# Scheduling of the interleaved adaLN modulation stream against its consumers in the fused two-layer DiT kernel

A Trainium2 kernel in Tile, reviewed for correctness before it was run.

## The reference

~~~python
import jax, jax.numpy as jnp
from jax import lax
import numpy as np
D_MODEL = 2048
BATCH = 1
SEQ = 256
DEPTH = 2
GRID_W = 64
CTX_LEN = 256
NA_HEADS = 8
HEAD_DIM = 128
NA_WIDTH = NA_HEADS * HEAD_DIM
CONV_CH = D_MODEL - NA_WIDTH
CONV_K = 3
WIN_ROWS = 8
WIN_COLS = 16
EVEN_IN = 3 * NA_WIDTH + 3 * CONV_CH
EVEN_SPLITS = (NA_WIDTH, 2 * NA_WIDTH, 3 * NA_WIDTH, 3 * NA_WIDTH + CONV_CH, 3 * NA_WIDTH + 2 * CONV_CH)
CHUNK = 128
SG_WIDTH = D_MODEL
SG_GROUPS = 16
SG_GROUP_DIM = SG_WIDTH // SG_GROUPS
FFN_HIDDEN = ((8 * D_MODEL // 3 + 255) // 256) * 256
EPS = 1e-6
NEG_INF = -1e30
kernel_name = "hybrid_natten_shortconv_gmlp_dit"
def rmsnorm(x, g):
    xf = x.astype(jnp.float32)
    y = xf * lax.rsqrt(jnp.mean(xf * xf, axis=-1, keepdims=True) + EPS)
    return (y * g.astype(jnp.float32)).astype(x.dtype)
def layernorm(x, g, b):
    xf = x.astype(jnp.float32)
    mu = jnp.mean(xf, axis=-1, keepdims=True)
    var = jnp.mean(jnp.square(xf - mu), axis=-1, keepdims=True)
    y = (xf - mu) * lax.rsqrt(var + EPS)
    return (y * g.astype(jnp.float32) + b.astype(jnp.float32)).astype(x.dtype)
def ada_mods(cond, w, b):
    m = jax.nn.silu(cond) @ w + b
    return jnp.split(m[:, None, :], 6, axis=-1)
def modulate(h, shift, scale):
    return h * (1.0 + scale) + shift
def heads(t):
    b, l, _ = t.shape
    return t.reshape(b, l, NA_HEADS, HEAD_DIM).transpose(0, 2, 1, 3)
def merge_heads(t):
    b, h, l, d = t.shape
    return t.transpose(0, 2, 1, 3).reshape(b, l, h * d)
def neighbourhood_attention(q, k, v, k_ctx, v_ctx, rpb, rows):
    b, h, s, d = q.shape
    kr = min(WIN_ROWS, rows)
    r = jnp.arange(rows)
    row_start = jnp.clip(r - kr // 2, 0, rows - kr)
    row_idx = row_start[:, None] + jnp.arange(kr)[None, :]
    col = jnp.arange(GRID_W)
    col_start = jnp.clip(col - WIN_COLS // 2, 0, GRID_W - WIN_COLS)
    col_mask = (col[None, :] >= col_start[:, None]) & (col[None, :] < col_start[:, None] + WIN_COLS)
    mask = jnp.tile(col_mask, (1, kr))
    qg = q.reshape(b, h, rows, GRID_W, d)
    kg = k.reshape(b, h, rows, GRID_W, d)[:, :, row_idx].reshape(b, h, rows, kr * GRID_W, d)
    vg = v.reshape(b, h, rows, GRID_W, d)[:, :, row_idx].reshape(b, h, rows, kr * GRID_W, d)
    dr = row_idx - r[:, None] + (WIN_ROWS - 1)
    dc = jnp.clip(col[None, :] - col[:, None], -(WIN_COLS - 1), WIN_COLS - 1) + (WIN_COLS - 1)
    bias = rpb[:, dr[:, None, :, None], dc[None, :, None, :]]
    bias = bias.reshape(h, rows, GRID_W, kr * GRID_W).astype(jnp.float32)
    scale = d ** -0.5
    s_loc = jnp.einsum('bhrqd,bhrkd->bhrqk', qg, kg).astype(jnp.float32) * scale + bias
    s_loc = jnp.where(mask, s_loc, NEG_INF)
    s_ctx = jnp.einsum('bhrqd,bhld->bhrql', qg, k_ctx).astype(jnp.float32) * scale
    p = jax.nn.softmax(jnp.concatenate([s_loc, s_ctx], axis=-1), axis=-1).astype(v.dtype)
    p_loc, p_ctx = p[..., :kr * GRID_W], p[..., kr * GRID_W:]
    out = (jnp.einsum('bhrqk,bhrkd->bhrqd', p_loc, vg)
           + jnp.einsum('bhrql,bhld->bhrqd', p_ctx, v_ctx))
    return out.reshape(b, h, s, d)
def context_attention(q, k, v):
    s = jnp.einsum('bhqd,bhkd->bhqk', q, k).astype(jnp.float32) * (q.shape[-1] ** -0.5)
    p = jax.nn.softmax(s, axis=-1).astype(v.dtype)
    return jnp.einsum('bhqk,bhkd->bhqd', p, v)
def short_gated_conv(u, gate_b, gate_c, w_conv):
    z = gate_c * u
    zp = jnp.pad(z, ((0, 0), (1, 1), (0, 0)))
    y = zp[:, :-2] * w_conv[0] + zp[:, 1:-1] * w_conv[1] + zp[:, 2:] * w_conv[2]
    return gate_b * y
def even_mixer(hx, hc, w_in, w_out, rpb, w_conv, rows, ctx_out):
    qx, kx, vx, bx, cx, ux = jnp.split(hx @ w_in, EVEN_SPLITS, axis=-1)
    if ctx_out:
        qc, kc, vc, bc, cc, uc = jnp.split(hc @ w_in, EVEN_SPLITS, axis=-1)
    else:
        kc, vc = jnp.split(hc @ w_in[:, NA_WIDTH:3 * NA_WIDTH], 2, axis=-1)
    kc_h, vc_h = heads(kc), heads(vc)
    attn_x = neighbourhood_attention(heads(qx), heads(kx), heads(vx), kc_h, vc_h, rpb, rows)
    mix_x = jnp.concatenate([merge_heads(attn_x), short_gated_conv(ux, bx, cx, w_conv)], axis=-1) @ w_out
    if not ctx_out:
        return mix_x, None
    attn_c = context_attention(heads(qc), kc_h, vc_h)
    mix_c = jnp.concatenate([merge_heads(attn_c), short_gated_conv(uc, bc, cc, w_conv)], axis=-1) @ w_out
    return mix_x, mix_c
def odd_mixer(h, w_in, w_out, ln_g, ln_b, w_s, b_s):
    z = jax.nn.gelu(h @ w_in)
    u, v = jnp.split(z, 2, axis=-1)
    v = layernorm(v, ln_g, ln_b)
    b, l, _ = v.shape
    n = l // CHUNK
    vg = v.reshape(b, n, CHUNK, SG_GROUPS, SG_GROUP_DIM)
    mixed = jnp.einsum('gts,bnsgc->bntgc', w_s, vg) + b_s.T[None, None, :, :, None]
    return (u * mixed.reshape(b, l, SG_WIDTH)) @ w_out
def swiglu(h, w_gate, w_up, w_down):
    return (jax.nn.silu(h @ w_gate) * (h @ w_up)) @ w_down
def setup_inputs(seed: int = 0) -> dict:
    key = jax.random.key(seed)
    ks = jax.random.split(key, 24)
    n_even = (DEPTH + 1) // 2
    n_odd = DEPTH // 2
    f32 = jnp.float32
    def nrm(k, shape, scale):
        return jax.random.normal(k, shape, f32) * scale
    return {
        "x": nrm(ks[0], (BATCH, SEQ, D_MODEL), 1.0),
        "c": nrm(ks[1], (BATCH, D_MODEL), 1.0),
        "ctx": nrm(ks[2], (BATCH, CTX_LEN, D_MODEL), 1.0),
        "c_ctx": nrm(ks[3], (D_MODEL,), 1.0),
        "ada_w": nrm(ks[4], (DEPTH, D_MODEL, 6 * D_MODEL), 0.5 * D_MODEL ** -0.5),
        "ada_b": nrm(ks[5], (DEPTH, 6 * D_MODEL), 0.02),
        "norm_mix_g": 1.0 + nrm(ks[6], (DEPTH, D_MODEL), 0.02),
        "norm_ffn_g": 1.0 + nrm(ks[7], (DEPTH, D_MODEL), 0.02),
        "ffn_w_gate": nrm(ks[8], (DEPTH, D_MODEL, FFN_HIDDEN), D_MODEL ** -0.5),
        "ffn_w_up": nrm(ks[9], (DEPTH, D_MODEL, FFN_HIDDEN), D_MODEL ** -0.5),
        "ffn_w_down": nrm(ks[10], (DEPTH, FFN_HIDDEN, D_MODEL), FFN_HIDDEN ** -0.5),
        "even_w_in": nrm(ks[11], (n_even, D_MODEL, EVEN_IN), D_MODEL ** -0.5),
        "even_w_out": nrm(ks[12], (n_even, NA_WIDTH + CONV_CH, D_MODEL), (NA_WIDTH + CONV_CH) ** -0.5),
        "rpb": nrm(ks[13], (n_even, NA_HEADS, 2 * WIN_ROWS - 1, 2 * WIN_COLS - 1), 0.1),
        "conv_w": nrm(ks[14], (n_even, CONV_K, CONV_CH), CONV_K ** -0.5),
        "odd_w_in": nrm(ks[15], (n_odd, D_MODEL, 2 * SG_WIDTH), D_MODEL ** -0.5),
        "odd_w_out": nrm(ks[16], (n_odd, SG_WIDTH, D_MODEL), SG_WIDTH ** -0.5),
        "sg_ln_g": 1.0 + nrm(ks[17], (n_odd, SG_WIDTH), 0.02),
        "sg_ln_b": nrm(ks[18], (n_odd, SG_WIDTH), 0.02),
        "sg_w": nrm(ks[19], (n_odd, SG_GROUPS, CHUNK, CHUNK), CHUNK ** -0.5),
        "sg_b": 1.0 + nrm(ks[20], (n_odd, SG_GROUPS, CHUNK), 0.02),
        "final_norm_g": 1.0 + nrm(ks[21], (D_MODEL,), 0.02),
    }
def reference(x, c, ctx, c_ctx, ada_w, ada_b, norm_mix_g, norm_ffn_g, ffn_w_gate, ffn_w_up,
              ffn_w_down, even_w_in, even_w_out, rpb, conv_w, odd_w_in, odd_w_out,
              sg_ln_g, sg_ln_b, sg_w, sg_b, final_norm_g):
    rows = x.shape[1] // GRID_W
    for i in range(DEPTH):
        j = i // 2
        ctx_needed = any(l % 2 == 0 for l in range(i + 1, DEPTH))
        sh_x, sc_x, g_x, shf_x, scf_x, gf_x = ada_mods(c, ada_w[i], ada_b[i])
        sh_c, sc_c, g_c, shf_c, scf_c, gf_c = ada_mods(c_ctx[None], ada_w[i], ada_b[i])
        hx = modulate(rmsnorm(x, norm_mix_g[i]), sh_x, sc_x)
        need_hc = (i % 2 == 0) or ctx_needed
        hc = modulate(rmsnorm(ctx, norm_mix_g[i]), sh_c, sc_c) if need_hc else None
        if i % 2 == 0:
            mix_x, mix_c = even_mixer(hx, hc, even_w_in[j], even_w_out[j], rpb[j], conv_w[j],
                                      rows, ctx_needed)
        else:
            mix_x = odd_mixer(hx, odd_w_in[j], odd_w_out[j], sg_ln_g[j], sg_ln_b[j], sg_w[j], sg_b[j])
            mix_c = (odd_mixer(hc, odd_w_in[j], odd_w_out[j], sg_ln_g[j], sg_ln_b[j], sg_w[j], sg_b[j])
                     if ctx_needed else None)
        x = x + g_x * mix_x
        hx = modulate(rmsnorm(x, norm_ffn_g[i]), shf_x, scf_x)
        x = x + gf_x * swiglu(hx, ffn_w_gate[i], ffn_w_up[i], ffn_w_down[i])
        if ctx_needed:
            ctx = ctx + g_c * mix_c
            hc = modulate(rmsnorm(ctx, norm_ffn_g[i]), shf_c, scf_c)
            ctx = ctx + gf_c * swiglu(hc, ffn_w_gate[i], ffn_w_up[i], ffn_w_down[i])
    return rmsnorm(x, final_norm_g)
_first_inputs = setup_inputs
def setup_inputs(seed=0):
    import zlib
    import numpy as np
    out = dict(_first_inputs(seed))
    spreads = {}
    factors = {'norm_mix_g': 4.555,
     'norm_ffn_g': 22.014,
     'rpb': 64.0,
     'sg_ln_g': 64.0,
     'sg_ln_b': 64.0,
     'sg_b': 64.0,
     'final_norm_g': 7.391}
    for name, (base, spread) in spreads.items():
        noise = np.random.default_rng([zlib.crc32(name.encode()), seed]).standard_normal(out[name].shape)
        drawn = base * np.exp(spread * noise) if base else spread * noise
        out[name] = __import__('jax').numpy.asarray(drawn.astype(out[name].dtype))
    for name, factor in factors.items():
        out[name] = (out[name] * factor).astype(out[name].dtype)
    return out
_narrow_inputs = setup_inputs
def setup_inputs(seed=0):
    out = dict(_narrow_inputs(seed))
    wider = {'sg_ln_g': 6.27, 'sg_ln_b': 6.39, 'sg_b': 6.42, 'final_norm_g': 3.02}
    for name, times in wider.items():
        mean = out[name].mean()
        out[name] = (mean + times * (out[name] - mean)).astype(out[name].dtype)
    return out
_drawn_inputs = setup_inputs
def setup_inputs(seed=0):
    import zlib
    import numpy as np
    out = dict(_drawn_inputs(seed))
    spreads = {}
    factors = {}
    for name, (base, spread) in spreads.items():
        noise = np.random.default_rng([zlib.crc32(name.encode()), seed]).standard_normal(out[name].shape)
        drawn = base * np.exp(spread * noise) if base else spread * noise
        out[name] = __import__('jax').numpy.asarray(drawn.astype(out[name].dtype))
    for name, factor in factors.items():
        out[name] = (out[name] * factor).astype(out[name].dtype)
    return out
~~~

## The kernel before

This version read memory that it had not written, or went out of bounds:

~~~text
RuntimeError: Attempt to read data for sbuf tensor A_0_ffn_129 (id: 14) accessed memory that's uninitialized
~~~

~~~python
from contextlib import ExitStack
import concourse.bass as bass
import concourse.tile as tile
from concourse import mybir
from concourse.masks import make_identity
from concourse._compat import with_exitstack
F32 = mybir.dt.float32
F32R = mybir.dt.float32r
AF = mybir.ActivationFunctionType
ALU = mybir.AluOpType
AX = mybir.AxisListType
PSUM = bass.MemoryType.PSUM
P = 128
D = 2048
KT = 16
TOK = 256
HEADS = 8
GRID = 64
ROWS = 4
KR = 4
RPB_R, RPB_C = 15, 31
HID = 5632
HT = HID // P
NB_H = HID // 512
EPS = 1e-6
NEG = -1e30
C_C, C_CTX, C_ADAB, C_GMIX, C_GFFN, C_CONV, C_SGB = 0, 16, 32, 224, 256, 288, 312
NCOL = 328
LAG = 3
AHEAD = 1
@with_exitstack
def tile_backbone(
    ctx: ExitStack,
    tc: tile.TileContext,
    cols: bass.AP,
    xT: bass.AP,
    cT: bass.AP,
    x: bass.AP,
    ada_first: bass.AP,
    ada_rest0: bass.AP,
    ada_rest1: bass.AP,
    ada_b: bass.AP,
    w_k0: bass.AP,
    w_v: bass.AP,
    w_k1: bass.AP,
    w_q: bass.AP,
    w_b: bass.AP,
    w_c: bass.AP,
    w_u: bass.AP,
    w_out0: bass.AP,
    rpb: bass.AP,
    w_gate: bass.AP,
    w_up: bass.AP,
    w_down: bass.AP,
    w_odd_in: bass.AP,
    w_out1: bass.AP,
    sg_ln_g: bass.AP,
    sg_ln_b: bass.AP,
    sg_wT: bass.AP,
    fin_g: bass.AP,
    out: bass.AP,
):
    nc = tc.nc
    const = ctx.enter_context(tc.tile_pool(name="const", bufs=1))
    big = ctx.enter_context(tc.tile_pool(name="big", bufs=6))
    rawp = ctx.enter_context(tc.tile_pool(name="rawp", bufs=5))
    hip = ctx.enter_context(tc.tile_pool(name="hip", bufs=5))
    lop = ctx.enter_context(tc.tile_pool(name="lop", bufs=5))
    adap = ctx.enter_context(tc.tile_pool(name="adap", bufs=3))
    accp = ctx.enter_context(tc.tile_pool(name="accp", bufs=2))
    rowp = ctx.enter_context(tc.tile_pool(name="rowp", bufs=4))
    stg = ctx.enter_context(tc.tile_pool(name="stg", bufs=10))
    tiny = ctx.enter_context(tc.tile_pool(name="tiny", bufs=5))
    mmp = ctx.enter_context(tc.tile_pool(name="mmp", bufs=4, space=PSUM))
    tpp = ctx.enter_context(tc.tile_pool(name="tpp", bufs=3, space=PSUM))
    scp = ctx.enter_context(tc.tile_pool(name="scp", bufs=1, space=PSUM))
    def big_f32(name):
        return big.tile([P, 4096], F32, tag="big", name=name)
    def big_r(name):
        return big.tile([P, 4096], F32R, tag="big", name=name).rearrange(
            "p (s k t) -> p s k t", s=2, k=8)
    def stage(name, dt=F32):
        return stg.tile([P, 512], dt, tag="stg", name=name)
    def mm_tile(name):
        return mmp.tile([P, 512], F32, tag="mm", name=name)
    def tp_tile(name):
        return tpp.tile([P, 512], F32, tag="tp", name=name)
    def sc_tile(name):
        return scp.tile([P, 512], F32, tag="sc", name=name)
    colt = const.tile([P, NCOL], F32, name="colt")
    nc.sync.dma_start(colt, cols)
    ident = const.tile([P, P], F32, name="ident")
    make_identity(nc, ident)
    ones = const.tile([P, P], F32, name="ones")
    nc.vector.memset(ones, 1.0)
    mhalf = const.tile([P, 4], F32, name="mhalf")
    nc.vector.memset(mhalf, -0.5)
    cpad = const.tile([P, KT, 32], F32, name="cpad")
    nc.gpsimd.memset(cpad, 0.0)
    s_c = const.tile([P, KT], F32, name="s_c")
    sel = const.tile([P, 2], F32, name="sel")
    idv = ident.rearrange("p (g c) -> p g c", c=32)
    nc.vector.tensor_reduce(out=sel, in_=idv[:, :, 0:2].rearrange("p g c -> p c g"),
                            axis=AX.X, op=ALU.add)
    mask = const.tile([P, GRID], F32, name="mask")
    nc.gpsimd.memset(mask, 0.0)
    for half in range(2):
        m = mask[64 * half:64 * half + 64]
        nc.gpsimd.affine_select(out=m[:, 0:48], in_=m[:, 0:48], compare_op=ALU.is_ge, fill=NEG,
                                base=-55, pattern=[[1, 48]], channel_multiplier=1)
        nc.gpsimd.affine_select(out=m[:, 16:64], in_=m[:, 16:64], compare_op=ALU.is_ge, fill=NEG,
                                base=70 - 16, pattern=[[-1, 48]], channel_multiplier=-1)
    nc.scalar.activation(cpad[:, :, 0:1], colt[:, C_C:C_C + 16].unsqueeze(2), AF.Silu)
    nc.scalar.activation(cpad[:, :, 1:2], colt[:, C_CTX:C_CTX + 16].unsqueeze(2), AF.Silu)
    nc.vector.tensor_copy(s_c, cpad[:, :, 0])
    def adab(l, sec, kt=0, n=16):
        o = C_ADAB + 96 * l + 16 * sec + kt
        return colt[:, o:o + n]
    def split(dst_hi, dst_lo, src):
        nc.scalar.activation(dst_hi, src, AF.Copy)
        nc.vector.tensor_tensor(out=dst_lo, in0=src, in1=dst_hi.bitcast(F32), op=ALU.subtract)
    def load_w(src):
        raw = rawp.tile([P, 1024], F32, tag="raw", name="raw")
        nc.sync.dma_start(raw, src)
        hi = hip.tile([P, 1024], F32R, tag="hi", name="hi")
        lo = lop.tile([P, 1024], F32R, tag="lo", name="lo")
        split(hi, lo, raw)
        return hi, lo
    def mm3(ps, lh, ll, rh, rl, first, last):
        nc.tensor.matmul(ps, lh, rh, start=first, stop=False)
        nc.tensor.matmul(ps, lh, rl, start=False, stop=False)
        nc.tensor.matmul(ps, ll, rh, start=False, stop=last)
    def rstd(dst, ssq, scale):
        n = dst.shape[1]
        v = tiny.tile([P, n], F32, tag="v%d" % n, name="v")
        nc.vector.tensor_scalar(v, ssq, scale, EPS, op0=ALU.mult, op1=ALU.add)
        nc.gpsimd.tensor_tensor(out=dst, in0=v, in1=mhalf[:, 0:n], op=ALU.pow)
    A = {}
    SH = {}
    GROW = {}
    for l in range(2):
        for part in ("mix", "ffn"):
            A[l, part] = const.tile([P, KT], F32, name="A_%d_%s" % (l, part))
            SH[l, part] = const.tile([P, KT], F32, name="SH_%d_%s" % (l, part))
    def gcol(l, part):
        o = (C_GMIX if part == "mix" else C_GFFN) + 16 * l
        return colt[:, o:o + 16]
    ada_plan = [(0, 2), (0, 3), (0, 4), (0, 5), (1, 0), (1, 1), (1, 3), (1, 4), (1, 2), (1, 5)]
    def ada_gen():
        for l, sec in ada_plan:
            for nb in range(4):
                src = ada_rest0[sec - 2, nb] if l == 0 else ada_rest1[sec, nb]
                acc = accp.tile([P, 512], F32, tag="acc", name="acc")
                for kc in range(8):
                    raw = adap.tile([P, 2, 512], F32, tag="ada", name="adaw")
                    nc.sync.dma_start(raw, src[kc])
                    for j in range(2):
                        kt = 2 * kc + j
                        if kt == 0:
                            nc.vector.tensor_scalar(acc, raw[:, j], s_c[:, 0:1], None, op0=ALU.mult)
                        else:
                            nc.vector.scalar_tensor_tensor(
                                out=acc, in0=raw[:, j], scalar=s_c[:, kt:kt + 1], in1=acc,
                                op0=ALU.mult, op1=ALU.add)
                    if kc < 7:
                        yield
                if sec in (2, 5):
                    row = rowp.tile([P, 512], F32, tag="row", name="row")
                    ab = stage("ab")
                    o = sec * D + nb * 512
                    nc.gpsimd.dma_start(ab, ada_b[l, o:o + 512].partition_broadcast(P))
                    nc.gpsimd.partition_all_reduce(row, acc, channels=P, reduce_op=bass.bass_isa.ReduceOp.add)
                    nc.gpsimd.tensor_tensor(out=row, in0=row, in1=ab, op=ALU.add)
                    GROW[l, sec, nb] = row
                else:
                    ps = sc_tile("adac")
                    for j in range(4):
                        nc.tensor.matmul(ps[:, j:j + 1], acc[:, 128 * j:128 * j + 128], ones[:, 0:1],
                                         start=True, stop=True)
                    part = "mix" if sec < 2 else "ffn"
                    k4 = slice(4 * nb, 4 * nb + 4)
                    if sec in (0, 3):
                        nc.vector.tensor_tensor(out=SH[l, part][:, k4], in0=ps[:, 0:4],
                                                in1=adab(l, sec)[:, k4], op=ALU.add)
                    else:
                        t4 = tiny.tile([P, 4], F32, tag="t4", name="t4")
                        nc.vector.tensor_tensor(out=t4, in0=ps[:, 0:4],
                                                in1=adab(l, sec)[:, k4], op=ALU.add)
                        nc.vector.scalar_tensor_tensor(out=A[l, part][:, k4], in0=t4, scalar=1.0,
                                                       in1=gcol(l, part)[:, k4],
                                                       op0=ALU.add, op1=ALU.mult)
                yield
    ada_it = ada_gen()
    ada_state = {"clock": 0.0, "done": 0}
    ADA_EVERY = 4.2
    def tick(us):
        ada_state["clock"] += us
        while ada_state["done"] * ADA_EVERY < ada_state["clock"] and ada_state["done"] < 320:
            next(ada_it, None)
            ada_state["done"] += 1
    xt = big_f32("xt").rearrange("p (k t) -> p k t", k=KT)
    ct = big_f32("ct").rearrange("p (k t) -> p k t", k=KT)
    for q in range(4):
        nc.sync.dma_start(xt[:, 4 * q:4 * q + 4], xT[:, 4 * q:4 * q + 4])
    for q in range(4):
        nc.sync.dma_start(ct[:, 4 * q:4 * q + 4], cT[:, 4 * q:4 * q + 4])
    ssq = sc_tile("ssq")
    for si, src in enumerate((xt, ct)):
        sq = big_f32("sq").rearrange("p (k t) -> p k t", k=KT)
        for q in range(4):
            nc.scalar.activation(sq[:, 4 * q:4 * q + 4], src[:, 4 * q:4 * q + 4], AF.Square)
        for t in range(2):
            for kt in range(KT):
                nc.tensor.matmul(ssq[:, 2 * si + t:2 * si + t + 1], sq[:, kt, 128 * t:128 * t + 128],
                                 ones[:, 0:1], start=(kt == 0), stop=(kt == KT - 1))
    r4 = const.tile([P, 4], F32, name="r4")
    rstd(r4, ssq[:, 0:4], 1.0 / D)
    diag = stage("diag")
    for i in range(4):
        nc.vector.tensor_scalar(diag[:, 128 * i:128 * i + 128], ident, r4[:, i:i + 1], None, op0=ALU.mult)
    rb = tp_tile("rb")
    nc.tensor.matmul(rb, ones, diag, start=True, stop=True)
    for si, src in enumerate((xt, ct)):
        for kt in range(KT):
            nc.vector.tensor_tensor(out=src[:, kt], in0=src[:, kt], in1=rb[:, 256 * si:256 * si + 256],
                                    op=ALU.mult)
    TX = [big_r("tx0"), big_r("tx1")]
    TC = [big_r("tc0"), big_r("tc1")]
    def xs(T, kt, t0=0, n=256):
        v = T[kt // 8]
        return v[:, 0, kt % 8, t0:t0 + n], v[:, 1, kt % 8, t0:t0 + n]
    mod = const.tile([P, KT, 2, 2], F32, name="mod")
    kps = [mm_tile("k0_%d" % f) for f in range(4)]
    for s in range(8):
        aps = tp_tile("aps")
        for kc in range(8):
            raw = adap.tile([P, 2, 512], F32, tag="ada", name="adaw")
            nc.sync.dma_start(raw, ada_first[s, kc])
            for j in range(2):
                kt = 2 * kc + j
                g = kt % 4
                nc.tensor.matmul(aps[32 * g:32 * g + 32, :], cpad[:, kt, :], raw[:, j],
                                 start=(kt < 4), stop=(kt >= 12), tile_position=(0, 32 * g))
        whl = load_w(w_k0[s])
        asb = stage("asb")
        nc.vector.tensor_copy(asb, aps)
        cps = sc_tile("cps")
        for j in range(4):
            nc.tensor.matmul(cps[:, 2 * j:2 * j + 2], asb[:, 128 * j:128 * j + 128], sel,
                             start=True, stop=True)
        for jj in range(2):
            kt = 2 * s + jj
            nc.vector.tensor_scalar(mod[:, kt, 0, :], cps[:, 2 * jj:2 * jj + 2],
                                    adab(0, 1, kt, 1), 1.0, op0=ALU.add, op1=ALU.add)
            nc.vector.tensor_scalar(mod[:, kt, 0, :], mod[:, kt, 0, :], gcol(0, "mix")[:, kt:kt + 1], None,
                                    op0=ALU.mult)
            nc.vector.tensor_scalar(mod[:, kt, 1, :], cps[:, 4 + 2 * jj:6 + 2 * jj],
                                    adab(0, 0, kt, 1), None, op0=ALU.add)
            for si, (src, T) in enumerate(((xt, TX), (ct, TC))):
                nc.vector.tensor_scalar(src[:, kt], src[:, kt], mod[:, kt, 0, si:si + 1],
                                        mod[:, kt, 1, si:si + 1], op0=ALU.mult, op1=ALU.add)
                th, tl = xs(T, kt)
                split(th, tl, src[:, kt])
        hi, lo = (w.rearrange("p (j n) -> p j n", j=2) for w in whl)
        for jj in range(2):
            kt = 2 * s + jj
            for f in range(4):
                fs = slice(128 * f, 128 * f + 128)
                for si, T in enumerate((TX, TC)):
                    th, tl = xs(T, kt)
                    mm3(kps[f][:, 256 * si:256 * si + 256], hi[:, jj, fs], lo[:, jj, fs], th, tl,
                        kt == 0 and si == 0, kt == KT - 1 and si == 1)
    KV = [big_f32("kv0"), None]
    def kT(h):
        return KV[h // 4][:, 512 * (h % 4):512 * (h % 4) + 512]
    def vv(h, i):
        o = 2048 + 512 * i + 128 * (h % 4)
        return KV[h // 4][:, o:o + 128]
    for f in range(4):
        eng = nc.vector.tensor_copy if f % 2 else nc.scalar.copy
        eng(KV[0][:, 512 * f:512 * f + 512], kps[f])
    def v_block(half):
        ps = [mm_tile("v%d_%d" % (half, i)) for i in range(4)]
        for kc in range(8):
            hi, lo = (w.rearrange("p (j n) -> p j n", j=2) for w in load_w(w_v[half, kc]))
            for i in range(4):
                for j in range(2):
                    kt = 2 * kc + j
                    lh, ll = xs((TX, TC)[i // 2], kt, 128 * (i % 2), 128)
                    mm3(ps[i], lh, ll, hi[:, j], lo[:, j], kt == 0, kt == KT - 1)
            tick(5.2)
        for i in range(4):
            eng = nc.vector.tensor_copy if i % 2 else nc.scalar.copy
            eng(KV[half][:, 2048 + 512 * i:2560 + 512 * i], ps[i])
    def stat_block(ps, src, parts):
        for c in range(2):
            hi, lo = (w.rearrange("p (k n) -> p k n", k=8) for w in load_w(src[c]))
            for k in range(8):
                kt = 8 * c + k
                for T, po in parts:
                    th, tl = xs(T, kt)
                    mm3(ps[:, po:po + 256], hi[:, k], lo[:, k], th, tl,
                        kt == 0 and po == 0, kt == KT - 1 and po == parts[-1][1])
            tick(2.6 * len(parts))
    v_block(0)
    KV[1] = big_f32("kv1")
    for f in range(4):
        ps = mm_tile("k1")
        stat_block(ps, w_k1[f], ((TX, 0), (TC, 256)))
        eng = nc.vector.tensor_copy if f % 2 else nc.scalar.copy
        eng(KV[1][:, 512 * f:512 * f + 512], ps)
    v_block(1)
    MIXA = big_r("mixa")
    MIXB = big_r("mixb")
    def q_tile(h):
        ps = mm_tile("q")
        stat_block(ps, w_q[h], ((TX, 0),))
        qt = stage("qt")[:, 0:TOK]
        pv = ps[:, 0:TOK]
        rev = bass.AP(pv.tensor, pv.offset + GRID - 1, [list(pv.ap[0]), [GRID, ROWS], [-1, GRID]])
        nc.scalar.activation(qt.rearrange("p (r c) -> p r c", c=GRID), rev, AF.Copy, scale=P ** -0.5)
        return qt
    def attention(h, t, qt):
        bias = stage("bias")[:, 0:KR * GRID].rearrange("p (r c) -> p r c", c=GRID)
        for r2 in range(2):
            r = 2 * t + r2
            off = h * RPB_R * RPB_C + (7 - r) * RPB_C - 48
            src = bass.AP(rpb.tensor, rpb.offset + off, [[1, GRID], [RPB_C, KR], [1, GRID]])
            nc.gpsimd.dma_start(bias[64 * r2:64 * r2 + 64], src)
        nc.gpsimd.tensor_tensor(out=bias, in0=bias, in1=mask.unsqueeze(1).to_broadcast([P, KR, GRID]),
                                op=ALU.add)
        sp = tp_tile("s")
        nc.tensor.matmul(sp, qt[:, 128 * t:128 * t + 128], kT(h), start=True, stop=True)
        s = stage("s")
        nc.scalar.copy(s[:, 256:512], sp[:, 256:512])
        nc.vector.tensor_tensor(out=s[:, 0:256], in0=sp[:, 0:256],
                                in1=bias.rearrange("p r c -> p (r c)"), op=ALU.add)
        mx = tiny.tile([P, 1], F32, tag="mx", name="mx")
        nc.vector.tensor_reduce(out=mx, in_=s, axis=AX.X, op=ALU.max, negate=True)
        pe = stage("pe")
        sm = tiny.tile([P, 1], F32, tag="sm", name="sm")
        nc.scalar.activation(pe, s, AF.Exp, bias=mx, accum_out=sm)
        rs = tiny.tile([P, 1], F32, tag="rs", name="rs")
        nc.vector.reciprocal(rs, sm)
        nc.vector.tensor_scalar(pe, pe, rs, None, op0=ALU.mult)
        tp = tp_tile("pt")
        for i in range(4):
            nc.tensor.transpose(tp[:, 128 * i:128 * i + 128], pe[:, 128 * i:128 * i + 128], ident)
        pt = stage("pts")
        nc.vector.tensor_copy(pt, tp)
        av = tp_tile("av")
        for i in range(4):
            nc.tensor.matmul(av[:, 0:128], vv(h, i), pt[:, 128 * i:128 * i + 128],
                             start=(i == 0), stop=(i == 3))
        pv = av[:, 0:128]
        rev = bass.AP(pv.tensor, pv.offset + GRID - 1, [list(pv.ap[0]), [GRID, 2], [-1, GRID]])
        dh = MIXA[:, 0, h, 128 * t:128 * t + 128].rearrange("p (r c) -> p r c", c=GRID)
        dl = MIXA[:, 1, h, 128 * t:128 * t + 128].rearrange("p (r c) -> p r c", c=GRID)
        split(dh, dl, rev)
    def conv_tile(i):
        def block(src, name):
            ps = mm_tile(name)
            stat_block(ps, src, ((TX, 0),))
            return ps
        cw = colt[:, C_CONV + 3 * i:C_CONV + 3 * i + 3]
        pu = block(w_u[i], "u")
        us = stage("us")
        nc.scalar.copy(us[:, 0:TOK], pu[:, 0:TOK])
        pc = block(w_c[i], "c")
        z = stage("z")
        nc.vector.memset(z[:, 0:1], 0.0)
        nc.vector.memset(z[:, TOK + 1:TOK + 2], 0.0)
        nc.vector.tensor_tensor(out=z[:, 1:TOK + 1], in0=pc[:, 0:TOK], in1=us[:, 0:TOK], op=ALU.mult)
        y = stage("y")
        yy = y[:, 0:TOK]
        nc.vector.tensor_scalar(yy, z[:, 0:TOK], cw[:, 0:1], None, op0=ALU.mult)
        for j in (1, 2):
            nc.vector.scalar_tensor_tensor(out=yy, in0=z[:, j:j + TOK], scalar=cw[:, j:j + 1], in1=yy,
                                           op0=ALU.mult, op1=ALU.add)
        pb = block(w_b[i], "b")
        nc.vector.tensor_tensor(out=yy, in0=pb[:, 0:TOK], in1=yy, op=ALU.mult)
        split(MIXB[:, 0, i, :], MIXB[:, 1, i, :], yy)
    qts = {0: q_tile(0), 1: q_tile(1)}
    for h in range(HEADS):
        for t in range(2):
            attention(h, t, qts[h])
        conv_tile(h)
        if h + 2 < HEADS:
            qts[h + 2] = q_tile(h + 2)
    x1 = big_f32("x1").rearrange("p (t n) -> p t n", t=2)
    for t in range(2):
        nc.sync.dma_start(x1[:, t], x[128 * t:128 * t + 128])
    ssqs = {}
    def new_ssq(key):
        ssqs[key] = tiny.tile([P, 4], F32, tag="ssq", name="ssq")
    def square_piece(key, t, nb):
        junk = stage("junk")
        nc.scalar.activation(junk, x1[:, t, 512 * nb:512 * nb + 512], AF.Square,
                             accum_out=ssqs[key][:, nb:nb + 1])
    def rms(key):
        tot = tiny.tile([P, 1], F32, tag="tot", name="tot")
        nc.vector.tensor_reduce(out=tot, in_=ssqs[key], axis=AX.X, op=ALU.add)
        r = tiny.tile([P, 1], F32, tag="r", name="r")
        rstd(r, tot, 1.0 / D)
        return r
    def put_T(dst, kt, t, src512):
        v = dst[kt // 8]
        ks = slice(kt % 8, kt % 8 + 4)
        ts = slice(128 * t, 128 * t + 128)
        s3 = src512.rearrange("p (k t) -> p k t", k=4)
        split(v[:, 0, ks, ts], v[:, 1, ks, ts], s3)
    def transpose4(src512, name):
        tp = tp_tile(name)
        for j in range(4):
            nc.tensor.transpose(tp[:, 128 * j:128 * j + 128], src512[:, 128 * j:128 * j + 128], ident)
        return tp
    def norm_T(key, t, l, part, dst):
        r = rms(key)
        for q in range(4):
            n = stage("n")
            nc.vector.tensor_scalar(n, x1[:, t, 512 * q:512 * q + 512], r, None, op0=ALU.mult)
            tp = transpose4(n, "ntp")
            hs = stage("hs")
            for j in range(4):
                kt = 4 * q + j
                js = slice(128 * j, 128 * j + 128)
                nc.scalar.activation(hs[:, js], tp[:, js], AF.Identity, bias=SH[l, part][:, kt:kt + 1],
                                     scale=A[l, part][:, kt:kt + 1])
            put_T(dst, 4 * q, t, hs)
    def residual(ps, t, nb, l, sec):
        g = stage("g")
        nc.vector.tensor_tensor(out=g, in0=ps, in1=GROW[l, sec, nb], op=ALU.mult)
        xv = x1[:, t, 512 * nb:512 * nb + 512]
        nc.vector.tensor_tensor(out=xv, in0=xv, in1=g, op=ALU.add)
    items = []
    def block(srcs, kts, lhs, evac, pre=None):
        ps = {}
        n = len(srcs)
        def run(ci, t, hi, lo):
            if ci == 0:
                if pre is not None:
                    pre(t)
                ps[t] = mm_tile("mm")
            for j in range(2):
                lh, ll = lhs(kts[2 * ci + j], t)
                mm3(ps[t], lh, ll, hi[:, j], lo[:, j], ci == 0 and j == 0, ci == n - 1 and j == 1)
            if ci == n - 1:
                evac(t, ps[t])
        for ci in range(n):
            items.append((srcs[ci], ci, run))
    def lhs_T(T):
        return lambda kt, t: xs(T, kt, 128 * t, 128)
    MIX0 = [MIXA, MIXB]
    for nb in range(4):
        def pre(t, nb=nb):
            if nb == 0:
                new_ssq(("f0", t))
        def evac(t, ps, nb=nb):
            residual(ps, t, nb, 0, 2)
            square_piece(("f0", t), t, nb)
        block([w_out0[nb, kc] for kc in range(8)], list(range(KT)), lhs_T(MIX0), evac, pre)
    def ffn(l, next_key):
        T = []
        groups = [(0, 4), (4, 8), (8, NB_H)]
        for gi, (b0, b1) in enumerate(groups):
            hid = {}
            for nb in range(b0, b1):
                sg = {}
                def pre_g(t, nb=nb):
                    if nb == 0:
                        if t == 0:
                            T.extend([big_r("tf0"), big_r("tf1")])
                        norm_T(("f%d" % l, t), t, l, "ffn", T)
                def evac_g(t, ps, sg=sg):
                    sg[t] = stage("sg")
                    nc.scalar.activation(sg[t], ps, AF.Silu)
                def evac_u(t, ps, sg=sg, nb=nb, b0=b0, hid=hid):
                    i = nb - b0
                    if t == 0 and i % 2 == 0:
                        hid[i // 2] = big_r("hid")
                    h = sg[t]
                    nc.vector.tensor_tensor(out=h, in0=ps, in1=h, op=ALU.mult)
                    tp = transpose4(h, "htp")
                    k0 = 4 * (i % 2)
                    v = hid[i // 2]
                    ts = slice(128 * t, 128 * t + 128)
                    s3 = tp.rearrange("p (k t) -> p k t", k=4)
                    split(v[:, 0, k0:k0 + 4, ts], v[:, 1, k0:k0 + 4, ts], s3)
                def lhs(kt, t):
                    return xs(T, kt, 128 * t, 128)
                block([w_gate[l, nb, kc] for kc in range(8)], list(range(KT)), lhs, evac_g, pre_g)
                block([w_up[l, nb, kc] for kc in range(8)], list(range(KT)), lhs, evac_u)
            for nb in range(4):
                def pre_d(t, nb=nb, gi=gi):
                    if nb == 0 and gi == len(groups) - 1 and next_key:
                        new_ssq((next_key, t))
                def evac_d(t, ps, nb=nb, gi=gi):
                    residual(ps, t, nb, l, 5)
                    if gi == len(groups) - 1:
                        square_piece((next_key, t), t, nb)
                def lhs_h(kt, t, hid=hid):
                    return xs(hid, kt, 128 * t, 128)
                nk = 4 * (b1 - b0)
                block([w_down[l, nb, kc] for kc in range(2 * b0, 2 * b1)], list(range(nk)),
                      lhs_h, evac_d, pre_d)
    ffn(0, "m1")
    T1 = []
    MIX1 = []
    V1 = []
    LNS = {}
    for nb in range(4):
        def pre(t, nb=nb):
            if nb == 0:
                if t == 0:
                    T1.extend([big_r("tm0"), big_r("tm1")])
                    V1.append(big_f32("v1").rearrange("p (t n) -> p t n", t=2))
                norm_T(("m1", t), t, 1, "mix", T1)
                LNS[t] = tiny.tile([P, 4, 6], F32, tag="lns", name="lns")
        def evac(t, ps, nb=nb):
            v = V1[0][:, t, 512 * nb:512 * nb + 512]
            nc.scalar.activation(v, ps, AF.Gelu_apprx_tanh)
            nc.vector.bn_stats(out=LNS[t][:, nb], in_=v)
            if nb == 3:
                mv = tiny.tile([P, 2], F32, tag="mv", name="mv")
                nc.vector.bn_aggr(out=mv, in_=LNS[t])
                rv = tiny.tile([P, 1], F32, tag="rv", name="rv")
                rstd(rv, mv[:, 1:2], 1.0)
                for q in range(4):
                    vq = V1[0][:, t, 512 * q:512 * q + 512]
                    lg = stage("lg")
                    lb = stage("lb")
                    nc.gpsimd.dma_start(lg, sg_ln_g[512 * q:512 * q + 512].partition_broadcast(P))
                    nc.gpsimd.dma_start(lb, sg_ln_b[512 * q:512 * q + 512].partition_broadcast(P))
                    nc.vector.tensor_scalar(vq, vq, mv[:, 0:1], rv, op0=ALU.subtract, op1=ALU.mult)
                    nc.vector.tensor_tensor(out=vq, in0=vq, in1=lg, op=ALU.mult)
                    nc.gpsimd.tensor_tensor(out=vq, in0=vq, in1=lb, op=ALU.add)
        block([w_odd_in[4 + nb, kc] for kc in range(8)], list(range(KT)),
              lambda kt, t: xs(T1, kt, 128 * t, 128), evac, pre)
    for nb in range(4):
        ws = {}
        def pre(t, nb=nb, ws=ws):
            if nb == 0 and t == 0:
                MIX1.extend([big_r("mo0"), big_r("mo1")])
            ws[t] = stage("ws")
            nc.gpsimd.dma_start(ws[t].rearrange("p (g t) -> p g t", g=4), sg_wT[:, 4 * nb:4 * nb + 4])
        def evac(t, ps, nb=nb, ws=ws):
            u = stage("ug")
            nc.scalar.activation(u, ps, AF.Gelu_apprx_tanh)
            sp = tp_tile("sgu")
            for j in range(4):
                g = 4 * nb + j
                js = slice(128 * j, 128 * j + 128)
                nc.tensor.matmul(sp[:, js], ws[t][:, js], V1[0][:, t, 128 * g:128 * g + 128],
                                 start=True, stop=True)
            for j in range(4):
                g = 4 * nb + j
                js = slice(128 * j, 128 * j + 128)
                nc.vector.scalar_tensor_tensor(out=u[:, js], in0=sp[:, js],
                                               scalar=colt[:, C_SGB + g:C_SGB + g + 1], in1=u[:, js],
                                               op0=ALU.add, op1=ALU.mult)
            tp = transpose4(u, "utp")
            put_T(MIX1, 4 * nb, t, tp)
        block([w_odd_in[nb, kc] for kc in range(8)], list(range(KT)),
              lambda kt, t: xs(T1, kt, 128 * t, 128), evac, pre)
    for nb in range(4):
        def pre(t, nb=nb):
            if nb == 0:
                new_ssq(("f1", t))
        def evac(t, ps, nb=nb):
            residual(ps, t, nb, 1, 2)
            square_piece(("f1", t), t, nb)
        block([w_out1[nb, kc] for kc in range(8)], list(range(KT)),
              lambda kt, t: xs(MIX1, kt, 128 * t, 128), evac, pre)
    ffn(1, "fin")
    def final(t):
        r = rms(("fin", t))
        for q in range(4):
            fg = stage("fg")
            nc.gpsimd.dma_start(fg, fin_g[512 * q:512 * q + 512].partition_broadcast(P))
            o = stage("o")
            nc.vector.scalar_tensor_tensor(out=o, in0=x1[:, t, 512 * q:512 * q + 512], scalar=r, in1=fg,
                                           op0=ALU.mult, op1=ALU.mult)
            nc.sync.dma_start(out[128 * t:128 * t + 128, 512 * q:512 * q + 512], o)
    n = len(items)
    loaded = {}
    def ensure(s):
        if s < n and s not in loaded:
            loaded[s] = [w.rearrange("p (j n) -> p j n", j=2) for w in load_w(items[s][0])]
    for s in range(n + LAG):
        for a in range(AHEAD + 1):
            ensure(s + a)
        for t, i in ((0, s), (1, s - LAG)):
            if 0 <= i < n:
                _, ci, run = items[i]
                run(ci, t, *loaded[i])
                if i == n - 1:
                    final(t)
        tick(2.65)
_OUTS = [((TOK, D), "float32")]
def _cols(v):
    n = v.shape[-1] // P
    return v.reshape(-1, n, P).transpose(2, 0, 1).reshape(P, -1)
def _moving(w):
    k, n = w.shape
    return w.reshape(k // 256, 2, P, n // 512, 512).transpose(3, 0, 2, 1, 4).reshape(n // 512, k // 256, P, 1024)
def _held(w):
    k, n = w.shape
    return w.reshape(2, 8, P, n // P, P).transpose(3, 0, 2, 1, 4).reshape(n // P, 2, P, 1024)
def _layout(np, i):
    win = i["even_w_in"][0]
    ada = i["ada_w"].reshape(2, 8, 2, P, 6, D)
    first = ada[0, :, :, :, 0:2].reshape(8, 2, P, 2, 8, 256)[:, :, :, ::-1]
    return [
        ("cols", np.concatenate([
            _cols(i["c"]), _cols(i["c_ctx"]), _cols(i["ada_b"]), _cols(i["norm_mix_g"]), _cols(i["norm_ffn_g"]),
            i["conv_w"][0].reshape(3, 8, P).transpose(2, 1, 0).reshape(P, 24),
            i["sg_b"][0].transpose(1, 0)], axis=1)),
        ("xT", i["x"][0].reshape(TOK, KT, P).transpose(2, 1, 0)),
        ("cT", i["ctx"][0].reshape(TOK, KT, P).transpose(2, 1, 0)),
        ("x", i["x"][0]),
        ("ada_first", first.transpose(4, 0, 2, 1, 3, 5).reshape(8, 8, P, 2, 512)),
        ("ada_rest0", ada[0, :, :, :, 2:].reshape(8, 2, P, 4, 4, 512).transpose(3, 4, 0, 2, 1, 5)),
        ("ada_rest1", ada[1].reshape(8, 2, P, 6, 4, 512).transpose(3, 4, 0, 2, 1, 5)),
        ("ada_b", i["ada_b"]),
        ("w_k0", _moving(win[:, 1024:1536])[0]),
        ("w_v", _moving(win[:, 2048:3072])),
        ("w_k1", _held(win[:, 1536:2048])),
        ("w_q", _held(win[:, 0:1024])),
        ("w_b", _held(win[:, 3072:4096])),
        ("w_c", _held(win[:, 4096:5120])),
        ("w_u", _held(win[:, 5120:6144])),
        ("w_out0", _moving(i["even_w_out"][0])),
        ("rpb", i["rpb"].reshape(-1)),
        ("w_gate", np.stack([_moving(w) for w in i["ffn_w_gate"]])),
        ("w_up", np.stack([_moving(w) for w in i["ffn_w_up"]])),
        ("w_down", np.stack([_moving(w) for w in i["ffn_w_down"]])),
        ("w_odd_in", _moving(i["odd_w_in"][0])),
        ("w_out1", _moving(i["odd_w_out"][0])),
        ("sg_ln_g", i["sg_ln_g"][0]),
        ("sg_ln_b", i["sg_ln_b"][0]),
        ("sg_wT", i["sg_w"][0].transpose(2, 0, 1)),
        ("fin_g", i["final_norm_g"]),
    ]
def kernel(**inputs):
    import numpy as np
    import concourse.bacc as bacc
    from concourse.bass_utils import run_bass_kernel_spmd
    nc = bacc.Bacc("TRN2", target_bir_lowering=False, num_devices=1)
    arrays, args = {}, []
    for name, a in _layout(np, {k: np.asarray(v) for k, v in inputs.items()}):
        a = np.ascontiguousarray(a)
        arrays["in_%s_dram" % name] = a
        args.append(nc.dram_tensor("in_%s_dram" % name, a.shape, mybir.dt.from_np(a.dtype),
                                   kind="ExternalInput").ap())
    for k, (shape, dtype) in enumerate(_OUTS):
        dt = mybir.dt.from_np(np.dtype(dtype))
        args.append(nc.dram_tensor("out_%d_dram" % k, shape, dt, kind="ExternalOutput").ap())
    with tile.TileContext(nc) as tc:
        tile_backbone(tc, *args)
    r = run_bass_kernel_spmd(nc, [arrays], core_ids=[0])
    return r.results[0]["out_0_dram"].reshape(1, TOK, D)
~~~

## The change

The adaLN projections for later sections are produced by a generator that `tick` advances in small steps between the main matmuls, paced by an estimated clock. The change adds `need(l, sec)`, which advances that generator until the named section has been fully emitted. `norm_T` calls it for its shift and scale sections, and `residual` calls it for its gate section. Every reader of `A`, `SH` and `GROW` therefore follows its writers in program order, and a print reports each step that had to be pulled forward.

~~~diff
--- before.py
+++ after.py
@@ -194,11 +194,19 @@
     ada_state = {"clock": 0.0, "done": 0}
     ADA_EVERY = 4.2
     def tick(us):
         ada_state["clock"] += us
+        if False: print("ada", ada_state)
         while ada_state["done"] * ADA_EVERY < ada_state["clock"] and ada_state["done"] < 320:
             next(ada_it, None)
             ada_state["done"] += 1
+    def need(l, sec):
+        n = 32 * (ada_plan.index((l, sec)) + 1)
+        while ada_state["done"] < n:
+            next(ada_it, None)
+            ada_state["done"] += 1
+            ada_state["late"] = ada_state.get("late", 0) + 1
+            print("late", l, sec, ada_state)
     xt = big_f32("xt").rearrange("p (k t) -> p k t", k=KT)
     ct = big_f32("ct").rearrange("p (k t) -> p k t", k=KT)
     for q in range(4):
         nc.sync.dma_start(xt[:, 4 * q:4 * q + 4], xT[:, 4 * q:4 * q + 4])
@@ -414,8 +422,11 @@
         for j in range(4):
             nc.tensor.transpose(tp[:, 128 * j:128 * j + 128], src512[:, 128 * j:128 * j + 128], ident)
         return tp
     def norm_T(key, t, l, part, dst):
+        secs = (0, 1) if part == "mix" else (3, 4)
+        for sec in secs:
+            need(l, sec)
         r = rms(key)
         for q in range(4):
             n = stage("n")
             nc.vector.tensor_scalar(n, x1[:, t, 512 * q:512 * q + 512], r, None, op0=ALU.mult)
@@ -427,8 +438,9 @@
                 nc.scalar.activation(hs[:, js], tp[:, js], AF.Identity, bias=SH[l, part][:, kt:kt + 1],
                                      scale=A[l, part][:, kt:kt + 1])
             put_T(dst, 4 * q, t, hs)
     def residual(ps, t, nb, l, sec):
+        need(l, sec)
         g = stage("g")
         nc.vector.tensor_tensor(out=g, in0=ps, in1=GROW[l, sec, nb], op=ALU.mult)
         xv = x1[:, t, 512 * nb:512 * nb + 512]
         nc.vector.tensor_tensor(out=xv, in0=xv, in1=g, op=ALU.add)
~~~

## The check

The check is the build for the chip, then a run in the instruction-level simulator with its race detector on. The run must end, and the outputs must be finite and agree with the reference within bounds. The ways it can end:

A. it passes
B. a data race: two accesses to the same memory (SBUF, PSUM or DRAM) that nothing orders, a PSUM bank conflict among them
C. a semaphore race: a wait that different increments can meet, or an increment or clear that is not ordered with a wait and can change what the wait sees
D. deadlock or hang: instructions wait on each other for ever, whether the build finds the cycle, the simulator stops, or the run times out
E. NaN or inf turns up in an output or on the way
F. wrong values: finite, but they differ from the reference by more than the check allows
G. a read of memory that was never written or still holds another tile's data, or an access out of bounds
H. the build refuses the kernel: no space, an operand or instruction that the hardware rules do not allow, or a check of the builder such as low-precision accumulation
I. the chip stops the program with an error

## The review, before the run

**The old fault, in numbers.** `ada_gen` yields 8 times per `nb` and 32 times per section, so section k of `ada_plan` is complete after 32(k+1) calls. Ticks before the item loop add up to 41.6 (`v_block(0)`) + 41.6 (k1) + 41.6 (`v_block(1)`) + 41.6 (q) + 124.8 (conv) = 291.2.

The first FFN item is s = 32, where the clock is 291.2 + 32·2.65 = 376.0, so `done` = ceil(376/4.2) = 90. Section (0,4) needs 96. Columns 12–15 of `A[0,"ffn"]` were therefore traced as read before they were written, which matches the reported tensor.

**Does `need` close it?** `n = 32 * (ada_plan.index((l, sec)) + 1)` gives 64 and 96. Six extra `next` calls run before `rms` and the activations of `norm_T`. The 96th call runs through the `A` write and stops at the trailing `yield`, so the count is not one short. Tile then sees write before read.

**Other consumers, required against done:**
- `residual` (0,2), s=7: 32 against 74.
- `residual` (0,5), s=103: 128 against 135.
- `norm_T` (1,"mix"), s=296: 192 against 257.
- `residual` (1,2), s=367: 288 against 301.
- `norm_T` (1,"ffn"), s=392: 256 against more than 300.
- `residual` (1,5), s=463: 320 against 320.

Only the first FFN norm is late. After the six extra steps, `tick` emits nothing until the clock passes 403.2 (about s=43). From there the trace is the one that already built. No call uses (0,0) or (0,1), so `index` cannot raise.

**`rowp`, 4 slots (least trust).**
- (0,5) rows start at step 104, s≈53. The (0,2) rows are last read at s=34.
- (1,2) rows start at step 264, s≈307. The (0,5) rows are last read at s=298.
- (1,5) row 0 is step 296, s≈358, before `residual` reads (1,2,0) at s=367 and 370. Its `partition_all_reduce` must wait for that slot while it holds one `acc` and one `ab` stage slot.

The awaited residual needs weight DMAs, matmuls, scalar and vector work and free stage slots. About five stage tiles fall in that window against ten slots, so there is no cycle. The previous version had this same tail and got through the build.

**Other slots.**
- Weights: items s−3 to s+1 are live, five against `bufs=5` in `hip` and `lop`.
- `big`: the peak is `x1`, `tm0`, `tm1`, `v1`, `mo0`, `mo1` = 6 of 6.
- PSUM: 4 + 3 + 1 = 8 banks.

**PSUM.** The K groups start only at `kt == 0 and si == 0`. The second half overwrites because the first start cleared the whole bank's bits, as the PSUM page of the Trainium skill describes. `aps` accumulates one group per 32-partition quadrant. The `adac` columns do not accumulate across matmuls.

**Code past the old stopping point.**
- `hid` index 4i+j matches `range(2*b0, 2*b1)` of `w_down`.
- `ssqs` keys f0, m1, f1 and fin are created in the `pre` hooks before use.
- The v half is `w_odd_in[4 + nb]` and the u half is `w_odd_in[nb]`.
- `sg_wT` is (s, g, t), so lhsT gives w_s·v. `C_SGB` is per token in the chunk.
- `Gelu_apprx_tanh` matches the JAX default. `bn_stats` runs on 512 columns, four chunks aggregated.
- `final` runs once per t, after the last `evac_d`.

**Layout and numerics.**
- Bias index 63−c+kc−48 = kc−c+15 is right, and offsets stay within 76..3643 of 3720.
- The mask gives c−8 ≤ kc ≤ c+7 with both edges clipped. It assumes that `affine_select` counts channels from the slice start.
- Three-term float32r products drop only lo·lo. Attention, SGU and ssq use plain fp32.
- Silu of strongly negative gates tends to zero.

**Races.** The extra instructions go through ordinary tiles, so Tile orders them. `print` acts only at trace time.

What remains doubtful is the part of the simulated run not reached before: tolerance with peaked softmax logits, and the late (1,5) rows.

A 0.82, B 0.02, C 0.01, D 0.03, E 0.02, F 0.06, G 0.02, H 0.01, I 0.01

Forecast: A

## The result

The version passed the check.

## Why

**The paired runs.** The version before failed reading `A_0_ffn_129`; the version after passes. The only functional changes are `need` and its calls, so the missing order between the modulation stream and its readers was the fault that stopped the earlier run. Tile derives dependencies from the traced order, so a read emitted ahead of its write gets no wait on that write.

**The count.** `ada_gen` yields seven times inside the `kc` loop and once after the evacuation, for each of four `nb`. A section is therefore 32 steps. Before the item loop the ticks sum to 291.2.

The first FFN item is index 32, because `w_out0` supplies 4 × 8 items. The clock is then 376.0 and `done` is 90. Section (0,4) ends at step 96, and 90 steps cover only its first three `nb`, so columns 12–15 of `A[0,"ffn"]` had no writer yet. SH's section (0,3) ended at step 64, which fits an error that names A.

**Why `need` closes it.** `n = 32 * (ada_plan.index((l, sec)) + 1)` gives 96 for (0,4). The 96th call runs through the write of `A[l, part][:, k4]` and stops at the yield after it. The calls stand above `r = rms(key)`, ahead of every activation that reads `SH` or `A`.

Slips that would break it (not run): without the `+ 1` the target is 64, no step is forced and the read is unwritten again. Checking only section 3 also leaves target 64. Placing the call after the activations restores the wrong order.

**The gate rows.** A missing `GROW[l, sec, nb]` would be a `KeyError` while tracing. The earlier version was traced through and stopped only at an sbuf read, so its gate rows were on time. The counts agree: 32 against 74, 128 against 135, 288 against 301, 320 against 320. For these shapes the `need` in `residual` forces nothing.

**Slots.** The six extra steps are emitted in the `pre` hook, before `ps[t] = mm_tile("mm")`. Each `adac` tile is written and read within one step, so the single `sc` slot is not held across them.

The tightest place is `rowp` with four slots. In code order, the `partition_all_reduce` of row (1,5,0) comes first, at about item step 357. The last `residual` read of row (1,2,0) comes later, at step 370. The earlier instruction waits for a slot that the later one frees. That later read needs weight DMAs, matmuls, scalar and vector work and about five stage tiles, while the waiter holds one `acc` and one `ab`. Nothing on its path needs the waiting row or a GpSimd instruction emitted after the waiter, so there is no cycle.

Once the clock passes 403.2 the emission order equals the earlier version's. That version got as far as an uninitialized-read error, so this tail had already been built.

**Numbers past the old stopping point.** The pass covers the second mixer, both FFNs and the final norm, which the earlier run did not show to be right.

**What is not settled.** The margin to the bounds is not shown, nor the `late` lines that were printed. The six forced steps come from counting. No run isolates the `need` in `norm_T` from the one in `residual`.

## On a chip

The exp, Silu and Gelu values on a chip come from ScalarE tables whose error is not zero; the Trainium skill's page "ScalarE: Activation LUTs" gives exp a generation budget of 400 ULP, and no run above shows how much room the outputs have. The pacing constants (4.2 and the values passed to `tick`) fix the emission order in the code. With `need` in place they no longer decide whether one of these reads precedes its write. They still shape the slot waits and may affect speed on a chip, and no timing is shown.

## The review in hindsight

The forecast was right. The deciding step was counting both sides of the race: `done` = 90 at the first FFN norm against the 96 that (0,4) needs. The review then checked that the 96th call "runs through the `A` write and stops at the trailing `yield`". That explained the earlier error by tensor name and showed that the new target is not one short.

Listing every other consumer against its required step was as useful, because it showed that the change alters the trace in one place only. That kept the slot question close to a version that had already been built.

The place it trusted least, the late (1,5) rows, was worked through to an absence of a cycle, and the pass agrees. Two step indices are one too high: steps 264 and 296 are emitted at s = 306 and 357, not 307 and 358. Neither changes an order.

One argument was left unused: the dictionary lookup of `GROW` would have failed during tracing, so the earlier run itself showed the gate rows to be on time.

## What to carry to other kernels

When a generator emits work in between other work, paced by an estimate, compare its step count at each consumer with the step at which that consumer's data is complete. A consumer that forces the generator forward must do so above its first read, to a target that includes the step performing the write. Then check what the earlier emission does to small slot pools: name the instruction whose read frees the slot, and confirm that nothing on its path needs the waiter or is queued behind it on the same engine.
